# A change to a kernel

A Trainium2 kernel in Tile. Each change is traced through the code before it is run; then its result is given, and at the end why.

## The inputs

From the reference program:

~~~python
D_MODEL = 1024
BATCH = 1
SEQ = 512
DEPTH = 2
HEAD_DIM = 64
NSA_HEADS = 8
NSA_KV_GROUPS = 1
NSA_HPG = NSA_HEADS // NSA_KV_GROUPS
SB_HEADS = 4
SB_HEAD_DIM = 128
ROPE_THETA = 500000.0
ROT_DIM = HEAD_DIM // 4
CMP_BLOCK = 32
CMP_STRIDE = 16
CMP_HIDDEN = 256
SEL_BLOCK = 64
SEL_TOP_N = 8
WINDOW = 512
Q_BLOCK = 128
D_FF = 4 * D_MODEL
RMS_EPS = 1e-6
NSA_W = NSA_HEADS * HEAD_DIM
KV_W = NSA_KV_GROUPS * HEAD_DIM
SB_W = SB_HEADS * SB_HEAD_DIM
IN_W = NSA_W + 6 * KV_W + 3 * NSA_HEADS + 3 * SB_W + 2 * D_MODEL
GRID_W = 64
CTX_LEN = 256
N_MIXERS = 2
D_FF_2 = 4 * D_MODEL
N_MOD = 6
NORM_EPS = 1e-6
MLA_HEADS = 8
MLA_NOPE = 128
MLA_ROPE = 64
MLA_V = 128
MLA_Q_RANK = 384
MLA_KV_RANK = 256
ROPE_BASE = 10000.0
GLA_HEADS = 4
GLA_DK = D_MODEL // 2 // GLA_HEADS
GLA_DV = D_MODEL // GLA_HEADS
GLA_GATE_RANK = 16
GLA_TAU = 16.0
GLA_CHUNK = 64
_drawn_inputs = setup_inputs
def setup_inputs(seed=0):
    out = dict(first_inputs(seed))
    for name, value in second_inputs(seed + 1).items():
        if name != "x":
            out[name + "_2"] = value
    return out
def setup_inputs(seed=0):
    import zlib
    import numpy as np
    out = dict(_drawn_inputs(seed))
    spreads = {}
    factors = {'ctx_2': 2.671,
     'norm_g_2': 5.792,
     'mla_g_q_2': 8.0,
     'mla_g_kv_2': 8.0,
     'gla_b_gate_2': 6.349,
     'gla_g_o_2': 8.0}
    for name, (base, spread) in spreads.items():
        noise = np.random.default_rng([zlib.crc32(name.encode()), seed]).standard_normal(out[name].shape)
        drawn = base * np.exp(spread * noise) if base else spread * noise
        out[name] = jnp.asarray(drawn.astype(out[name].dtype))
    for name, factor in factors.items():
        out[name] = (out[name] * factor).astype(out[name].dtype)
    return out
~~~

## The kernel

This version passes the check below. Parts that the changes do not touch are left out, as marked.

~~~python
import math
from contextlib import ExitStack
from fractions import Fraction
import numpy as np
import concourse.bass as bass
import concourse.tile as tile
from concourse import mybir
from concourse.masks import make_identity
F32 = mybir.dt.float32
F32R = mybir.dt.float32r
I32 = mybir.dt.int32
AF = mybir.ActivationFunctionType
# ... lines 13 to 23 left out
SQK = 12
# ... lines 25 to 35 left out
        self.sl = [slice(a, a + 256) for a in range(0, n, 256)]
        self.all = slice(0, n)
        self.x = self.y = self.ht = self.r = self.acc = None
        self.chain = {}
class Builder:
# ... lines 41 to 51 left out
        self.wp = pool("wp", 2)
# ... lines 53 to 56 left out
        self.mm = pool("mm", 2, space=PSUM)
        self.sp = pool("sp", 4, space=PSUM)
        self.tp = pool("tp", 2, space=PSUM)
    def t(self, pool, shape, dt=F32, tag=None, bufs=None):
        self.n += 1
        kw = {}
        if tag is not None:
            kw["tag"] = tag
        if bufs is not None:
            kw["bufs"] = bufs
        return pool.tile(shape, dt, name=f"{tag or 'c'}_{self.n}", **kw)
    def ps(self, shape=(P, 512), dt=F32, pool=None, tag="mm"):
# ... lines 69 to 91 left out
        S.chain[sl.start] = gen
# ... lines 93 to 99 left out
    def ready(self, S, sl, ahead=True):
# ... lines 101 to 112 left out
    def act(self, out, in_, func, **kw):
# ... lines 114 to 118 left out
        elif func in (AF.Exp, AF.Ln) and self.table is not None:
# ... lines 120 to 128 left out
    def split(self, x, h, l):
        i = self.nc.scalar.copy(h, x).ins
        self.nc.vector.tensor_tensor(l, x, h.bitcast(F32), op=ALU.subtract)
        return i
    def wload(self, ap, both=False, pool=None, raws=(), after=()):
# ... lines 134 to 139 left out
        for a, b in ((0, hk), (hk, kt)):
            if a < b:
# ... lines 142 to 150 left out
                for x in range(a, b, step):
# ... lines 152 to 156 left out
                    e.tensor_tensor(l[:, x:z], raw[:, x - a:z - a], h[:, x:z].bitcast(F32), op=ALU.subtract)
        return h, l
    def wload_turned(self, ap, w):
# ... lines 160 to 163 left out
        h, lo = (o.rearrange("p k (b a e) -> p k b a e", a=2, b=2) for o in w)
        for b in range(2):
            nc.scalar.copy(h[:, :, b], x[:, :, :, b])
            nc.gpsimd.tensor_tensor(lo[:, :, b], x[:, :, :, b], h[:, :, b].bitcast(F32), op=ALU.subtract)
    def mac3(self, ps, wh, wl, mh, ml, first, last):
        nc = self.nc
        nc.tensor.matmul(ps, wh, mh, start=first, stop=False)
        nc.tensor.matmul(ps, wl, mh, start=False, stop=False)
        nc.tensor.matmul(ps, wh, ml, start=False, stop=last)
# ... lines 173 to 175 left out
    def feat_steps(self, out, ht, w, ms, sl, pool=None):
        ps = (self.ps(pool=self.sp, tag="s") if pool else self.ps())[:ms.stop - ms.start, :sl.stop - sl.start]
        out.append(ps)
        kt = len(ht)
        for k in range(kt):
            h, lo = ht[k]
            self.mac3(ps, w[0][:, k, ms], w[1][:, k, ms], h[:, sl], lo[:, sl], k == 0, k == kt - 1)
            yield
    def tok_steps(self, out, ht, w, n, i, pool=None):
        nc = self.nc
        ps = (self.ps(pool=self.sp, tag="s") if pool else self.ps())[:, :n]
        out.append(ps)
        sl = slice(i * P, (i + 1) * P)
        kt = len(ht)
        for k in range(kt):
            h, lo = ht[k]
            nc.tensor.matmul(ps, h[:, sl], w[0][:, k, :n], start=k == 0, stop=False)
            nc.tensor.matmul(ps, h[:, sl], w[1][:, k, :n], start=False, stop=False)
            nc.tensor.matmul(ps, lo[:, sl], w[0][:, k, :n], start=False, stop=k == kt - 1)
# ... lines 195 to 207 left out
        self.act(r, ps, AF.Ln, scale=1.0 / dim, bias=self.eps)
# ... lines 209 to 211 left out
    def inv_rms_cols(self, acc, dim, col, ps=None):
        nc = self.nc
        ps = (self.ps(pool=self.sp, tag="s") if ps is None else ps)[:, :2]
# ... lines 215 to 217 left out
        self.act(col, ps, AF.Ln, scale=1.0 / dim, bias=self.eps)
# ... lines 219 to 221 left out
    def total(self, acc, ps=None, first=True, last=True):
        if ps is None:
            ps = self.ps(pool=self.sp, tag="s")[:, :acc.shape[-1]]
        self.nc.tensor.matmul(ps, self.ones, acc, start=first, stop=last)
# ... lines 226 to 232 left out
    def add_sq(self, acc, x, first, s=None, eng=None):
        nc = self.nc
        if first:
            nc.scalar.activation(acc, x, AF.Square)
        else:
            if s is None:
                s = self.t(self.rp, [P, 256], F32, tag="sq", bufs=1)[:, :x.shape[-1]]
            nc.scalar.activation(s, x, AF.Square)
# ... lines 241 to 251 left out
        S.ht = [self.hpair(S.n) for _ in range(KT)]
    def scratch(self, S, k, sl):
        if S.y is not None:
            return S.y[:, k, sl]
        return self.t(self.tmp, [P, 512], F32, tag="t")[:, :256]
    def sum_sq(self, S, k, sl, ps):
        q = self.scratch(S, k, sl)
        self.nc.scalar.activation(q, S.x[:, k, sl], AF.Square)
        return self.total(q, ps, k == 0, k == KT - 1)
    def prep_plain(self, S, sl, gs, steps):
        nc = self.nc
        ps = None
        for k in steps:
            h, lo = (p[:, sl] for p in S.ht[k])
            x, g = S.x[:, k, sl], gs[:, k:k + 1]
            nc.scalar.activation(h, x, AF.Copy, scale=g)
            nc.vector.scalar_tensor_tensor(lo, x, g, h.bitcast(F32), op0=ALU.mult, op1=ALU.subtract)
# ... lines 269 to 271 left out
    def prep_mod(self, S, sl, gs, sh, steps):
        nc = self.nc
        ps = None
# ... lines 275 to 279 left out
        for k in range(KT):
            h, lo = (p[:, sl] for p in S.ht[k])
# ... lines 282 to 284 left out
            nc.vector.scalar_tensor_tensor(lo, t, sh[:, k:k + 1], h.bitcast(F32), op0=ALU.add, op1=ALU.subtract)
            yield
    def r_cols(self, r, sl, rc, first=0):
# ... lines 288 to 310 left out
        ps = self.ps(pool=self.tp, tag="tp")
# ... lines 312 to 317 left out
        ps = self.ps(pool=self.tp, tag="tp")
# ... lines 319 to 350 left out
        nc.gpsimd.memset(self.visb, 0.0)
        nc.gpsimd.affine_select(out=self.visb, in_=self.visb, pattern=[[P, 4], [-16, 32]], base=-31,
                                channel_multiplier=1, compare_op=ALU.is_ge, fill=-1e30)
        self.vis = self.t(c, [P, 4, 32], F32, tag="vis")
        nc.gpsimd.memset(self.vis, 1.0)
        nc.gpsimd.affine_select(out=self.vis, in_=self.vis, pattern=[[P, 4], [-16, 32]], base=-31,
                                channel_multiplier=1, compare_op=ALU.is_ge, fill=0.0)
        with self.tc.tile_pool(name="vec", bufs=1, reuse_waits="tile") as vp:
            self.rope_tables(vp)
            v2 = self.t(vp, [P, P], F32, tag="v2")
            nc.gpsimd.memset(v2, 0.0)
            row = 0
            self.vrow = {}
            for name, pat in (("ada_b_2", "l (k p) -> (l k) p"), ("mla_g_q_2", "l (k p) -> (l k) p"),
                              ("mla_g_kv_2", "l (k p) -> (l k) p"), ("gla_g_o_2", "l (k p) -> (l k) p"),
                              ("c_2", "l (k p) -> (l k) p"), ("c_ctx_2", "(k p) -> k p")):
                v = self.i[name].rearrange(pat, p=P)
                nc.sync.dma_start(v2[row:row + v.shape[0]], v)
                self.vrow[name] = row
                row += v.shape[0]
            self.g2 = self.t(c, [P, P], F32, tag="g2")
            ps = self.ps(pool=self.tp, tag="tp")
            nc.tensor.transpose(ps[:, :P], v2, self.ident)
            nc.scalar.copy(self.g2, ps[:, :P])
            self.sc = self.t(c, [P, 2, 8], F32, tag="sc")
            e = self.t(vp, [P, 16], F32, tag="silu")
            r0 = self.vrow["c_2"]
            cc = self.g2[:, r0:r0 + 16]
            nc.vector.tensor_scalar(e, cc, -1.0, 80.0, op0=ALU.mult, op1=ALU.min)
            self.act(e, e, AF.Exp)
            nc.vector.tensor_scalar(e, e, 1.0, None, op0=ALU.add)
            nc.vector.reciprocal(e, e)
            nc.vector.tensor_tensor(self.sc.rearrange("p a k -> p (a k)"), cc, e, op=ALU.mult)
    def vcol(self, name, k):
        c = self.vrow[name] + k
        return self.g2[:, c:c + 1]
    def rope_tables(self, vp):
        nc = self.nc
        ang = self.t(vp, [P, 4, 8], F32, tag="ang")
        for j, f in enumerate(ROPE_FREQ):
            nc.vector.tensor_scalar(ang[:, :, j], self.pos, f, None, op0=ALU.mult)
        x = self.t(vp, [P, 3, 4, 8], F32, tag="x3")
        n2 = self.t(vp, [P, 4, 8], F32, tag="n2")
        n1 = self.t(vp, [P, 4, 8], F32, tag="n1")
        tt = self.t(vp, [P, 4, 8], F32, tag="tt")
        big = 1.5 * 2.0 ** 23
        ts, stt = nc.vector.tensor_scalar, nc.vector.scalar_tensor_tensor
        ts(n2, ang, 2.0 ** -20, big, op0=ALU.mult, op1=ALU.add)
        ts(n2, n2, -big, None, op0=ALU.add)
        stt(tt, n2, -(2.0 ** 20), ang, op0=ALU.mult, op1=ALU.add)
        ts(n1, tt, 2.0 ** -10, big, op0=ALU.mult, op1=ALU.add)
        ts(n1, n1, -big, None, op0=ALU.add)
        stt(x[:, 0], n1, -(2.0 ** 10), tt, op0=ALU.mult, op1=ALU.add)
        (a20, b20), (a10, b10) = C20, C10
        ts(x[:, 1], n1, a10, None, op0=ALU.mult)
        ts(x[:, 2], n2, a20, None, op0=ALU.mult)
        xf = x.rearrange("p a b c -> p (a b c)")
        kk = self.t(vp, [P, 96], F32, tag="kk")
        def reduce(v, k):
            ts(k, v, 1.0 / (2 * math.pi), big, op0=ALU.mult, op1=ALU.add)
            ts(k, k, -big, None, op0=ALU.add)
            for piece in TWO_PI:
                stt(v, k, -piece, v, op0=ALU.mult, op1=ALU.add)
        reduce(xf, kk)
        s = self.t(vp, [P, 32], F32, tag="s32")
        nc.vector.tensor_tensor(s, xf[:, 0:32], xf[:, 32:64], op=ALU.add)
        nc.vector.tensor_tensor(s, s, xf[:, 64:96], op=ALU.add)
        stt(s, n1.rearrange("p a b -> p (a b)"), b10, s, op0=ALU.mult, op1=ALU.add)
        stt(s, n2.rearrange("p a b -> p (a b)"), b20, s, op0=ALU.mult, op1=ALU.add)
        reduce(s, kk[:, :32])
        c2 = self.t(vp, [P, 32], F32, tag="c32")
        ts(c2, s, math.pi / 2, -2 * math.pi, op0=ALU.is_gt, op1=ALU.mult)
        stt(c2, s, math.pi / 2, c2, op0=ALU.add, op1=ALU.add)
        lim = 3.1415925
        ts(s, s, lim, -lim, op0=ALU.min, op1=ALU.max)
        ts(c2, c2, lim, -lim, op0=ALU.min, op1=ALU.max)
        self.cos = self.t(self.const, [P, 4, 8], F32, tag="cos")
        self.sin = self.t(self.const, [P, 4, 8], F32, tag="sin")
        self.act(self.sin.rearrange("p a b -> p (a b)"), s, AF.Sin)
        self.act(self.cos.rearrange("p a b -> p (a b)"), c2, AF.Sin)
# ... lines 431 to 449 stand in the diff
            y = S.y[:, m, sl]
            if c == 0:
                nc.scalar.copy(y, ps)
            else:
                nc.vector.tensor_tensor(y, y, ps, op=ALU.add)
            if last:
                self.add_sq(S.acc[:, sl], y, m == 0, None, nc.gpsimd if sl.start and m < KT - 1 else nc.vector)
        w = []
        for u in range(2):
            w.append(self.wload(wv[:, 4 * c:4 * c + 4, u * 512:(u + 1) * 512]))
            if not last:
                for m in range(4):
                    for S, ht in zip(streams, parts):
                        put(S, 4 * u + m, S.all, self.feat_major(ht, w[u], slice(m * P, (m + 1) * P), S.all, m % 2))
                        self.tick()
        if last:
            for S, ht in zip(streams, parts):
                for sl in S.sl:
                    end = tail(S, sl) if tail and sl is S.sl[-1] else None
                    for m in range(KT):
                        ms = slice((m % 4) * P, (m % 4 + 1) * P)
                        put(S, m, sl, self.feat_major(ht, w[m // 4], ms, sl))
                        if m:
                            self.tick(LAST_TICKS[self.stage])
                        if end:
                            next(end)
                    if end:
                        self.settle()
                    self.chain(S, sl, end or finish(S, sl))
    def out_proj(self, w, streams, parts, finish):
        nc = self.nc
        self.stage += 1
        wv = w.rearrange("(k p) n -> p k n", p=P)
        part = dict(zip(streams, parts))
        def group(S, sl, w, m):
            ps = self.feat_major(part[S], w, slice((m % 2) * P, (m % 2 + 1) * P), sl)
            n = sl.stop - sl.start
            nc.scalar.copy(S.y[:, m, sl], ps)
            self.add_sq(S.acc[:, sl], ps, m == 0, self.t(self.tmp, [P, 512], F32, tag="t")[:, :n],
                        nc.gpsimd if m < 4 or sl.start and m < KT - 1 else nc.vector)
        unit = lambda u: self.wload(wv[:, :, u * 256:(u + 1) * 256])
        for u in range(2):
            w = unit(u)
            for m in range(2 * u, 2 * u + 2):
                for S in streams:
                    group(S, S.all, w, m)
        w = [unit(2), unit(3)]
        for S in streams:
            for sl in S.sl:
                for m in range(4, KT):
                    group(S, sl, w[m // 2 - 2], m)
                    if m > 4:
                        self.tick(OUT_TICKS[self.stage])
                self.chain(S, sl, finish(S, sl))
    def out_proj_rest(self, w, S, G, finish):
        nc = self.nc
        self.stage += 1
        wv = w.rearrange("(k p) n -> p k n", p=P)
        wb = self.wload(wv[:, :, 768:1024])
        wa = self.wload(wv[:, 6:8, 0:768])
        for i, sl in enumerate(S.sl):
            for n, m in enumerate((6, 7, 0, 1, 2, 3, 4, 5)):
                y = S.y[:, m, sl]
                if m < 6:
                    ps = self.feat_major(G.parts[6:8], wa, slice(m * P, (m + 1) * P), sl)
                    nc.vector.tensor_tensor(y, ps, G.y[m][i], op=ALU.add)
                else:
                    ps = self.feat_major(G.parts, wb, slice((m - 6) * P, (m - 5) * P), sl)
                    nc.scalar.copy(y, ps)
                self.add_sq(S.acc[:, sl], y, n == 0, self.t(self.tmp, [P, 512], F32, tag="t")[:, :256],
                            nc.gpsimd if n < 4 else nc.vector)
                if n or i:
                    self.tick(OUT_TICKS[self.stage])
            self.chain(S, sl, finish(S, sl))
    def mlp(self, w1, w2, streams, pool, finish, bg=None, tail=None):
        v1 = w1.rearrange("(k p) n -> p k n", p=P)
        v2 = w2.rearrange("(k p) n -> p k n", p=P)
        hid = {}
        def first(c):
            for S in streams:
                nb = 16 if len(streams) == 1 else 12
                hid[c, S] = [(self.t(pool, [P, S.n], F32R, tag=f"hid{S.n}", bufs=nb),
                              self.t(pool, [P, S.n], F32R, tag=f"hid{S.n}", bufs=nb)) for _ in range(4)]
            w = []
            for u in range(2):
                if bg is not None:
                    next(bg, None)
                    next(bg, None)
                w.append(self.wload(v1[:, :, c * 512 + u * 256:c * 512 + (u + 1) * 256], c == 0 and self.stage < 3))
                if c:
                    for m in range(2):
                        for S in streams:
                            part(w, c, S, S.all, 2 * u + m)
            if c == 0:
                for S in streams:
                    for sl in S.sl:
                        self.ready(S, sl)
                        for m in range(4):
                            part(w, c, S, sl, m)
                            self.tick(FIRST_TICKS[self.stage])
# ... lines 550 to 556 stand in the diff
                first(c + 1)
            if bg is not None:
                for _ in range(BG):
                    next(bg, None)
            self.second(v2, c, c == 7, [hid.pop((c, S)) for S in streams], streams, finish, tail)
        if bg is not None:
            for _ in bg:
                pass
    def gn(self, blk, l, i):
        c = blk * 64 + (l * 4 + i) * 8
        return self.g1[:, c:c + 8]
    def load_x(self, S, pool):
        nc = self.nc
        xt = []
        for i in range(4):
            if i == 2:
                self.norm_vectors()
                self.first = self.first_w(0, 512)
            a = self.t(pool, [P, D], F32, tag="xt", bufs=4)
            nc.sync.dma_start(a, self.i["x"][0, i * P:(i + 1) * P, :])
            xt.append(a)
        def steps(sl):
            i0 = sl.start // P
            for k in range(0, KT, 2):
                ps = self.ps(pool=self.tp, tag="tp")
                for kk in range(2):
                    for i in range(2):
                        c = (2 * kk + i) * P
                        nc.tensor.transpose(ps[:, c:c + P], xt[i0 + i][:, (k + kk) * P:(k + kk + 1) * P], self.ident)
                e = nc.scalar.copy if k % 4 else nc.vector.tensor_copy
                e(S.x[:, k:k + 2, sl], ps.rearrange("p (k n) -> p k n", k=2))
                yield k
                yield k + 1
        return steps
    def rope(self, src, dst, i, nh, pool):
        nc = self.nc
        x = src[:, :, 0:16].rearrange("p h (b e) -> p h b e", b=2)
        o = dst[:, :, 0:16].rearrange("p h (b e) -> p h b e", b=2)
        cos = self.cos[:, i, :][:, None, :].to_broadcast([P, nh, 8])
        sin = self.sin[:, i, :][:, None, :].to_broadcast([P, nh, 8])
        a = self.t(pool, [P, nh, 2, 8], F32, tag="ropea")
        b = self.t(pool, [P, nh, 2, 8], F32, tag="ropeb")
        for q in range(2):
            nc.vector.tensor_tensor(a[:, :, q], x[:, :, q], cos, op=ALU.mult)
            nc.vector.tensor_tensor(b[:, :, q], x[:, :, 1 - q], sin, op=ALU.mult)
        nc.vector.tensor_tensor(o[:, :, 0], a[:, :, 0], b[:, :, 0], op=ALU.subtract)
        nc.vector.tensor_tensor(o[:, :, 1], a[:, :, 1], b[:, :, 1], op=ALU.add)
    def first_w(self, l, c):
        w_in = self.i["w_in"][l].rearrange("(k p) n -> p k n", p=P)
        return self.wload(w_in[:, :, c:c + 256], True)
    def nsa_keys(self, l, S, w_in, N, pool, kp, between):
        nc = self.nc
        w0 = self.first or self.first_w(l, 512)
        wq = None if self.first else self.first_w(l, 0)
        self.first = None
        N.kth = self.t(pool, [P, 2, 512], F32R, tag="kth", bufs=1)
        N.ktl = self.t(pool, [P, 2, 512], F32R, tag="ktl", bufs=1)
        N.vsp = self.t(pool, [P, 4, 2, 2, 64], F32R, tag="vsp", bufs=1)
        k2 = self.t(kp, [P, 512], F32, tag="k2", bufs=1)
        v2 = self.t(kp, [P, 512], F32, tag="v2", bufs=1)
        N.gates = self.t(pool, [P, 4, 24], F32, tag="gates", bufs=1)
        N.qf = [self.t(pool, [P, 512], F32, tag="qf", bufs=4) for _ in range(4)]
        rc8 = self.t(pool, [P, 4], F32, tag="rc8", bufs=1)
        rc = S.rc
        kvs = []
        N.next, N.raw = 2, [self.cmp_raw(l, N, n) for n in range(2)]
        def query(w, u, i):
            ps = self.tok_major(S.ht, w, 256, i, u == 0)
            N.last = [nc.scalar.activation(N.qf[i][:, u * 256:(u + 1) * 256], ps, AF.Copy, scale=rc8[:, i:i + 1]).ins]
        def turn_cmp(i):
            sl = slice(i * P, (i + 1) * P)
            pt = self.ps(pool=self.tp, tag="tp")
            nc.tensor.transpose(pt[:, :P], kvs[i][:, 0:P], self.ident)
            o = 1 if i == 0 else 0
            for q, dst in ((0, k2), (64, v2)):
                nc.scalar.copy(dst[0:64, sl], pt[q:q + 64, :P])
                nc.vector.tensor_copy(dst[64:128, i * P - 1 + o:(i + 1) * P - 1], pt[q:q + 64, o:P])
        def keys(i):
            kvf = kvs[i]
            kv4 = kvf[:, 128:384].rearrange("p (t x d) -> p t x d", t=2, x=2)
# ... lines 637 to 641 left out
            self.split(vv, N.vsp[:, i, :, 0], N.vsp[:, i, :, 1])
# ... lines 643 to 648 left out
        def turn_keys(i, kd):
# ... lines 650 to 653 left out
            self.split(pt[:, :256].rearrange("p (t q) -> p t q", t=2), N.kth[:, :, sl], N.ktl[:, :, sl])
        nc.vector.memset(k2[64:128, 511:512], 0.0)
        nc.vector.memset(v2[64:128, 511:512], 0.0)
        for sl in S.sl:
# ... lines 658 to 713 left out
        at = self.turn_blocks(uk, kp)
        ps = self.ps()
# ... lines 716 to 719 left out
        self.split(ps[:, :32], N.kch, N.kcl)
        at = self.turn_blocks(uv, kp)
        at4 = self.t(kp, [P, 2, 4, 32], F32, tag="at4", bufs=1)
        nc.vector.tensor_copy(at4, at[:, :, None, :].to_broadcast([P, 2, 4, 32]))
        ps = self.ps()
# ... lines 725 to 727 left out
        self.split(ps[:, :64], vc[:, 0], vc[:, 1])
# ... lines 729 to 755 left out
    def compress(self, l, kv, src, pet, pool, N):
# ... lines 757 to 764 left out
        self.split(a, st[:, :, 0], st[:, :, 1])
        ps = self.ps(pool=self.sp, tag="s")
# ... lines 767 to 789 left out
        at = self.t(pool, [P, 2, 32], F32, tag="cat", bufs=2)
# ... lines 791 to 795 left out
        tiles = {}
# ... lines 797 to 826 left out
    def q_turned(self, qf, pool, tag):
# ... lines 828 to 830 left out
        self.split(qv, hl[:, :, 0], hl[:, :, 1])
# ... lines 832 to 853 left out
    def nsa_cmp(self, i, N, T, pool):
        nc = self.nc
        ps = self.ps(pool=self.sp, tag="s")
# ... lines 857 to 864 left out
        nc.vector.tensor_tensor(sc, sc, st[:, 0][:, :, None].to_broadcast([P, 8, 32]), op=ALU.subtract)
# ... lines 866 to 878 left out
        self.split(pt[:, :256].rearrange("p (g q) -> p g q", g=2), T.pch, T.pcl)
# ... lines 880 to 912 left out
    def nsa_out(self, i, pr, pp, N, T, outs, pool):
# ... lines 914 to 920 left out
        def turn(j):
# ... lines 922 to 928 left out
            self.split(pt.rearrange("p (t q) -> p t q", t=2), th, tl)
# ... lines 930 to 946 left out
        sl = slice(i * P, (i + 1) * P)
        self.split(o, outs[pr][0][:, sl], outs[pr][1][:, sl])
    def stick_breaking(self, l, S, w_in, extra, before_out, pool):
# ... lines 950 to 954 left out
        def project(u):
            for q, (base, sc) in enumerate(((920, P ** -0.5), (920 + 512, 1.0))):
                w = self.wload(w_in[:, :, base + u * 256:base + (u + 1) * 256])
                for x in range(2):
# ... lines 959 to 963 left out
                    lo = self.t(pool, [P, 512], F32R, tag="sqk", bufs=SQK)
                    self.split(f, h, lo)
                    parts[q, 2 * u + x] = (h, lo)
        def values():
            for u in range(2):
                w = self.wload(w_in[:, :, c0 + u * 256:c0 + (u + 1) * 256])
                for i in range(4):
# ... lines 971 to 975 left out
                    self.split(f, svh[i][:, sl], svl[i][:, sl])
# ... lines 977 to 990 left out
    def sb_weights(self, heads, pool):
        nc = self.nc
        zs, sph, spl, at = {}, {}, {}, {}
        for h, q, k in heads:
            for j in (3, 2, 1, 0):
# ... lines 996 to 1008 left out
                self.split(e, sph[h, j], spl[h, j])
                zs[h, j] = z
                self.fill(2)
        for h, _, _ in heads:
            for j in (3, 2, 1, 0):
# ... lines 1014 to 1025 left out
                self.split(a, ah, al)
# ... lines 1027 to 1029 left out
    def sb_out(self, at, heads, svh, svl, pool):
        outs = []
        for h in heads:
# ... lines 1033 to 1037 left out
            self.ahead = [self.split(po, *outs[-1])]
# ... lines 1039 to 1050 left out
    def hybrid(self, l, S, xd):
# ... lines 1052 to 1080 left out
        with tc.tile_pool(name=f"mid{l}", bufs=1, reuse_waits="tile") as mp:
# ... lines 1082 to 1085 left out
            with tc.tile_pool(name=f"sb{l}", bufs=2, reuse_waits="tile") as pool:
# ... lines 1087 to 1089 left out
                for u, w in enumerate(ws):
                    for m in range(4):
# ... lines 1092 to 1104 left out
                        h, lo = self.hpair()
                        nc.scalar.activation(h, a, AF.Copy, scale=0.5)
                        nc.vector.scalar_tensor_tensor(lo, a, 0.5, h.bitcast(F32), op0=ALU.mult, op1=ALU.subtract)
                        mt.append((h, lo))
                self.reload()
        return mt
    def block1(self):
# ... lines 1112 to 1126 left out
        for sl in L.sl:
            self.chain(L, sl, to_hybrid(0, sl, steps(sl)))
        for l in range(2):
            mt = self.hybrid(l, L, xd[l])
            if l == 1:
                C = Stream(CTX)
# ... lines 1133 to 1164 left out
    def ada(self, l, pool):
# ... lines 1166 to 1172 left out
        def part(acc):
# ... lines 1174 to 1180 left out
            for a, hl in zip(acc, out):
                self.split(a, *hl)
# ... lines 1183 to 1280 left out
    def mla(self, L, C):
        nc, tc = self.nc, self.tc
        od = self.dram.tile([8, P, CTX + SEQ], F32, name="mla_o")
        M = type("M", (), {})()
# ... lines 1285 to 1287 left out
        with ExitStack() as last:
# ... lines 1289 to 1317 left out
            def split_low(S, sl, name, gname, parts, n):
                for k in range(n):
                    c = raw[name, S][:, k, sl]
                    g = self.vcol(gname, k)
                    h, lo = (p[:, sl] for p in parts[S][k])
                    nc.scalar.activation(h, c, AF.Copy, scale=g)
                    nc.vector.scalar_tensor_tensor(lo, c, g, h.bitcast(F32), op0=ALU.mult, op1=ALU.subtract)
                    yield
            def low_rank_r(S, sl, name, dim, r, col, f):
                a = acc[name, S][:, sl]
                o = sl.start // P + (0 if S is C else 2)
# ... lines 1329 to 1332 left out
                if r is not None:
# ... lines 1334 to 1339 left out
            def rotary_key(S, sl, w):
                ps = self.feat_major(S.ht, w, slice(0, 64), sl)
                kr = self.t(rpool, [P, 256], F32, tag="krt", bufs=1)
                if S is C:
# ... lines 1344 to 1349 left out
                self.split(kr, M.kr[S][0][:, sl], M.kr[S][1][:, sl])
# ... lines 1351 to 1379 left out
    def mla_heads(self, M, L, C, od, enter):
# ... lines 1381 to 1405 left out
        def key(x, S, k):
# ... lines 1407 to 1411 left out
            self.split(f, *k[x, S])
# ... lines 1413 to 1418 left out
        def project(hp, pool):
# ... lines 1420 to 1422 left out
            def query(x, S):
# ... lines 1424 to 1426 left out
                self.split(out[0], *q[x, S])
            def rope(S):
# ... lines 1429 to 1431 left out
                if S is L:
# ... lines 1433 to 1435 left out
                for r, o in zip((slice(0, 64), slice(64, 128)), qr[S]):
                    nc.scalar.copy(o[r], src[r])
                    t = slice(64 - r.start, 128 - r.start)
                    nc.vector.tensor_tensor(o[t], src[r], o[r].bitcast(F32), op=ALU.subtract)
            def value(i):
# ... lines 1441 to 1445 left out
                for k in range(2):
                    h, lo = M.kv[S][k]
                    nc.tensor.matmul(p3, h[:, sl], wv[0][:, k], start=k == 0, stop=False)
                    nc.tensor.matmul(p3, h[:, sl], wv[1][:, k], start=False, stop=False)
                    nc.tensor.matmul(p3, lo[:, sl], wv[0][:, k], start=False, stop=k == 1)
                f = self.t(self.tmp, [P, 512], F32, tag="t")[:, :256]
                nc.scalar.activation(f, ps, AF.Copy, scale=M.kc[:, i:i + 1])
                self.split(f, vh[:, i].rearrange("p h d -> p (h d)"), vl[:, i].rearrange("p h d -> p (h d)"))
# ... lines 1454 to 1515 left out
    def mla_soft(self, S, sl, q, k, qr, x, M, L, C, pool):
        nc = self.nc
        keys = ((C, 0), (L, 1)) if S is L else ((C, 0),)
# ... lines 1519 to 1521 left out
        for i in range(2):
            c = sl.start // P + i
            qs = slice(c * P, (c + 1) * P)
            col = M.qc[:, (0 if S is C else 2) + c:(0 if S is C else 2) + c + 1]
# ... lines 1526 to 1537 left out
            if S is L:
# ... lines 1539 to 1544 left out
            if S is L:
# ... lines 1546 to 1550 left out
    def mla_out(self, h, S, sl, pb, head, L, C, od, pool, parts):
# ... lines 1552 to 1554 left out
        nk = (CTX + (SEQ if S is L else 0)) // P
        po = self.ps()[:, :256]
        def turn(j):
# ... lines 1558 to 1563 left out
            self.split(pt, th, tl)
# ... lines 1565 to 1576 left out
        if parts is not None:
            self.split(po, *(p[:, sl] for p in parts))
# ... lines 1579 to 1581 left out
        off = sl.start + (CTX if S is L else 0)
        nc.sync.dma_start(od[h, :, off:off + 256], o)
    def mixed_parts(self, od, n, off, ks=range(KT)):
        out = []
        for k in ks:
            t = self.t(self.tmp, [P, 512], F32, tag="t")[:, :n]
            self.nc.sync.dma_start(t, od[k, :, off:off + n])
            h, lo = self.hpair(n)
            self.split(t, h, lo)
            out.append((h, lo))
# ... lines 1592 to 1597 left out
    def gla_first(self, L, C):
# ... lines 1599 to 1607 left out
        nc.gpsimd.tensor_tensor(w1[1][:, :, :, 0:16], raw, w1[0][:, :, :, 0:16].bitcast(F32), op=ALU.subtract)
# ... lines 1609 to 1613 left out
    def gla(self, L, C, pool, late):
# ... lines 1615 to 1621 left out
        def low_rank(S, sl):
            z = G.z[S][:, sl]
            ps = self.feat_major(S.ht, w1, slice(0, 64), sl)
            for a in range(2):
                r, r2 = slice(32 * a, 32 * a + 16), slice(64 + 32 * a, 64 + 32 * a + 16)
                nc.scalar.copy(z[r], ps[r])
                nc.vector.tensor_tensor(z[r2], ps[r], z[r].bitcast(F32), op=ALU.subtract)
        def head(hd, dense):
# ... lines 1630 to 1633 left out
            def key(S, sl):
                out = []
                yield from self.feat_steps(out, S.ht, wkq, slice(0, P), sl)
                off = 0 if S is C else CTX
# ... lines 1638 to 1642 left out
            def value(i):
# ... lines 1644 to 1646 left out
                self.split(out[0], *J.v[i])
            if dense:
                wkq, wv = first_qk, first_v
                for S, sl in runs:
# ... lines 1651 to 1653 left out
                    if S is L:
                        yield from query(sl)
                    o = sl.start // P + (0 if S is C else 2)
# ... lines 1657 to 1710 left out
        nc.gpsimd.tensor_tensor(G.w2[1], w2r, G.w2[0].bitcast(F32), op=ALU.subtract)
# ... lines 1712 to 1727 left out
    def gla_head(self, hd, J, G, L, C, yd, pool):
# ... lines 1729 to 1733 left out
        def state(a, k, i, S):
# ... lines 1735 to 1738 left out
            if S is None:
# ... lines 1740 to 1744 left out
        def scaled(a, i, S):
            h = self.t(pool, [P, 256], F32R, tag="gsh", bufs=2)
            lo = self.t(pool, [P, 256], F32R, tag="gsl", bufs=2)
            col = ec[i][:, a, 0:1]
            nc.scalar.activation(h, S, AF.Copy, scale=col)
            nc.vector.scalar_tensor_tensor(lo, S, col, h.bitcast(F32), op0=ALU.mult, op1=ALU.subtract)
            return h, lo
        def gates(i, hd=hd):
# ... lines 1753 to 1764 left out
            nc.vector.scalar_tensor_tensor(e, pg, 0.0, e, op0=ALU.min, op1=ALU.subtract)
            gh = self.t(pool, [P, 2, P], F32R, tag="ggh", bufs=2)
            gl = self.t(pool, [P, 2, P], F32R, tag="ggl", bufs=2)
            self.split(e.rearrange("p (a n) -> p a n", a=2), gh, gl)
# ... lines 1769 to 1792 left out
        def turn(i):
# ... lines 1794 to 1797 left out
            if i >= 2:
                xs[i] = pair("gx", 2, (P, 2, P))
                self.split(x, *xs[i])
                qf[i], qb[i] = pair("gqf", 4), pair("gqb", 3)
                self.split(y[:, 0], *qf[i])
                self.split(y[:, 1], *qb[i])
            if i != 2:
                kb[i] = pair("gkb", 2)
                self.split(pt[:, P:2 * P], *kb[i])
            if i != 5:
                kf[i] = pair("gkf", 4)
                self.split(pt[:, 0:P], *kf[i])
        def inside(i):
# ... lines 1811 to 1824 left out
            self.split(m, *a)
# ... lines 1826 to 1833 left out
        S = Sf = None
# ... lines 1835 to 1856 left out
        S = Sf
        ys = {}
        def close(i):
# ... lines 1860 to 1866 left out
            nc.scalar.activation(y, o, AF.Square, accum_out=w)
# ... lines 1868 to 1872 left out
        def put(i):
            c = i - 2
            pt = self.ps(pool=self.tp, tag="tp")
            for x in range(2):
# ... lines 1877 to 1879 left out
                if hd == 3 and c % 2:
                    sl = slice((c - 1) * P, (c + 1) * P)
                    self.split(yt[x][:, sl], *(p[:, sl] for p in G.parts[6 + x]))
# ... lines 1883 to 1900 left out
    def block2(self, L, C, xld):
# ... lines 1902 to 1904 left out
        for l in range(2):
            streams = [L, C] if l == 0 else [L]
            self.leaving = ExitStack()
            xp = self.leaving.enter_context(tc.tile_pool(name=f"ffmx{l}", bufs=1, side="right", reuse_waits="tile"))
            with tc.tile_pool(name=f"ffmh{l}", bufs=1, reuse_waits="tile") as pool:
                for S, xd in zip(streams, (xld if l == 0 else xl1, self.xcd)):
# ... lines 1911 to 1914 left out
                def mid_step(S, sl):
                    m = self.mod[l, 0 if S is L else 1]
                    S.ht = parts[0 if S is L else 1]
                    return self.prep_mod(S, sl, m[:, 4], m[:, 3], self.residual(S, sl, m[:, 2]))
                def end_step(S, sl, l=l):
                    s = 0 if S is L else 1
                    steps = self.residual(S, sl, self.mod[l, s][:, 5])
                    if l == 0:
                        m = self.mod[1, s]
                        yield from self.prep_mod(S, sl, m[:, 1], m[:, 0], steps)
                        if S is L:
# ... lines 1926 to 1928 left out
                if l == 0:
                    self.out_proj(self.i["mla_w_o_2"][0], streams, parts, mid_step)
# ... lines 1931 to 1933 left out
                self.mlp(self.i["mlp_w1_2"][l], self.i["mlp_w2_2"][l], streams, pool, end_step, tail=tail)
# ... lines 1935 to 2056 left out
~~~

## The check

Each version is built for the chip and then run in the instruction-level simulator with its race detector on. The run must end, and the outputs must be finite and agree with the reference within bounds. A version can fail by a data race, a semaphore race, a deadlock, NaN or inf, wrong values, a read of memory that it has not written, or a refusal by the build. The simulator fills memory that was never written with NaN and refuses most reads of bytes that still belong to an earlier tile. Tile gives a tile its slot at its first write; tiles of one tag take their slots in the order in which the code first writes them, while other ready work may be reordered; a deadlock over slots is found when the kernel is built.

## Change 1, to the kernel above

~~~diff
--- before.py
+++ after.py
@@ -431,19 +431,16 @@
         self.reload()
         self.dump("cos", self.cos)
         self.dump("sin", self.sin)
-    def square_parts(self, ps, r, h, lo, quick):
+    def square_parts(self, ps, r, h, lo):
         nc = self.nc
         a = self.t(self.tmp, [P, 512], F32, tag="t")[:, :ps.shape[-1]]
         if r is not None:
             nc.vector.scalar_tensor_tensor(a, ps, 0.0, r, op0=ALU.max, op1=ALU.mult)
+            nc.scalar.activation(ps, a, AF.Square)
         else:
             nc.scalar.activation(a, ps, AF.Relu)
-        nc.scalar.activation(h, a, AF.Square)
-        if quick:
-            nc.scalar.activation(a, a, AF.Square)
-        else:
-            nc.vector.tensor_tensor(a, a, a, op=ALU.mult)
-        nc.vector.tensor_tensor(lo, a, h.bitcast(F32), op=ALU.subtract)
+            nc.vector.scalar_tensor_tensor(ps, ps, 0.0, a, op0=ALU.max, op1=ALU.mult)
+        self.split(ps, h, lo)
     def second(self, wv, c, last, parts, streams, finish, tail):
         nc = self.nc
         def put(S, m, sl, ps):
@@ -550,7 +547,7 @@
         def part(w, c, S, sl, m):
             ps = self.feat_major(S.ht, w[m // 2], slice((m % 2) * P, (m % 2 + 1) * P), sl, c == 0 and m % 2)
             h, lo = hid[c, S][m]
-            self.square_parts(ps, None if S.r is None else S.r[:, sl], h[:, sl], lo[:, sl], c == 0)
+            self.square_parts(ps, None if S.r is None else S.r[:, sl], h[:, sl], lo[:, sl])
         first(0)
         for c in range(8):
             if c < 7:
~~~

### Trace

1. The diff, hunk by hunk.
- The signature of `square_parts` loses `quick`.
- The `r` branch: `a` (tag `t`, SBUF) is still written from `ps` and `r`. A new `nc.scalar.activation(ps, a, AF.Square)` then writes the PSUM tile back.
- The other branch: Relu goes into `a`, then a new VectorE `scalar_tensor_tensor(ps, ps, 0.0, a, ...)` works in place in PSUM.
- The tail: the old writes of `h` and `lo` from `a` become `self.split(ps, h, lo)`, which reads PSUM twice.
- The call in `part` drops `c == 0`. No shapes, tags or slices change. The life of `ps` does change.

2. The call. The printed call site passes four arguments (`ps`, `r`, `h`, `lo`), and the new signature takes four. `quick` is not read anywhere in the new body. Any caller in left-out lines cannot be seen. Nothing fails here.

3. Are the operands legal? `ps` has the default `dt=F32`. The Trainium skill lets ScalarE and VectorE write 4-byte dtypes to PSUM, and allows a VectorE instruction one tensor input from PSUM. `scalar_tensor_tensor(ps, ps, 0.0, a)` has `ps` in PSUM and `a` in SBUF. The subtract in `split` has `x` in PSUM and `h` in SBUF. GpSimd has no part in it. All are legal.

4. Are the values the same? With `r`, `a = max(ps,0)*r` and `ps = a^2`. Without it, `a = relu(ps)` and `ps = max(ps,0)*a`, again the square. Then `h` is the F32R copy and `lo` the remainder, as before. The in-place write has the same pattern as its input, so each element is read before its own place is written. Written-bits are untouched by ScalarE and VectorE, and `feat_steps` opens the next group with `k == 0` as `start`. Values agree.

5. Ordering of the new PSUM accesses. The matmuls, the VectorE or ScalarE read, the write back, the copy and the subtract all name one tile, and Tile puts semaphores on RAW, WAR and WAW dependences, with same-bank pairs of two engines serialized. No race is visible.

6. When is `ps` released now? Before: its only reader was the line writing `a`, so the slot returned once `a` existed, whatever became of `h`. After: `nc.scalar.copy(h, x)` and `tensor_tensor(l, x, ...)` in `split` are its last readers. So a slot of `ps` returns only after `h` and `lo` have slots and are written. Question: can `h` ever have to wait for work that itself needs a `ps` slot?

7. The slots of `h`. In `first(c)`, `nb = 16 if len(streams) == 1 else 12`, tag `f"hid{S.n}"`, four pairs per stream, so 8 tiles per chunk and stream. The loop runs `first(0)`, then for each `c` calls `first(c + 1)` before `second(c)`. With one stream, 16 slots hold chunks `c` and `c+1` entirely. Chunk `c-1` has been consumed by `second(c-1)`, earlier in the code. No cycle arises there.

8. Two streams: `streams = [L, C] if l == 0 else [L]` in `block2`, and `self.mlp(..., streams, ...)` follows. L uses `hid512` and C uses `hid256`, 12 slots each. By hand:
- `first(0)`: each stream writes 8 tiles, so 8 of 12 are taken.
- `first(1)`, u=0, m=0 and 1: four more tiles per stream, 12 of 12 taken.
- `first(1)`, u=1, m=2: the 13th tile of `hid512` and of `hid256` is due.

A slot frees only when every reader of a tile of chunk 0 has finished. Those readers are the matmuls of `second(0)`: `put(S, 4 * u + m, S.all, self.feat_major(ht, w[u], ...))`, with `ht` being all four pairs and all eight output groups reading them. So pair 2 of chunk 1 waits for `second(0)` to read chunk 0 to the end.

9. The PSUM side. In `part`, the last argument is `c == 0 and m % 2`, which is False for c=1. The body of `feat_major` is left out, but `feat_steps` shows the choice: `self.ps(pool=self.sp, tag="s") if pool else self.ps()`, and the default is `tag="mm"`, with `self.mm = pool("mm", 2, space=PSUM)`. The order of first writes under `mm` at c=1, u=1 is:
- (m=2, L) takes slot A. Its matmuls end, `a` is made and `ps` rewritten. Then `scalar.copy(h, ps)` needs the 13th `hid512` slot.
- (m=2, C) takes slot B, and stops the same way at the 13th `hid256` slot.
- (m=3, L) and (m=3, C) need `mm` slots, and neither A nor B returns.
- `second(0)`, u=0, m=0: its pool argument is `m % 2` = 0, so it is also `mm`, and stands behind them in the tag's order.

10. Does any reordering help? Other ready work may be reordered, but tiles of one tag are first written in code order. Even if `second(0)` could overtake, its even groups would find both `mm` slots held. The odd groups use `s` and could run, but the even ones must also read chunk 0 before any `hid` slot frees. So `hid` waits for `second(0)`, `second(0)` waits for `mm`, and `mm` waits for `hid`. The cycle is closed.

11. Would the same count close a cycle in the earlier version? There, `ps` left once `a` was written, so the four groups m=2,3 parked in four `t` tiles instead. The even groups of `second(0)` got their `mm` slots, and `put` for `last` False uses only `S.y` and `ps`, no `t`. The 12 in `nb` therefore rested on `ps` being freed independently of `hid`. The number of `t` slots is in left-out lines. The new code does not need it for the finding, since `mm` alone blocks.

12. Remaining places. `first(0)` with `sp` for odd m: the hid slots are free there, so `ps` drains. The one-stream phase closed in step 7. The added ScalarE Square sits between VectorE work of the same tile and changes only timing.

13. Weighing. Operands, values and ordering hold. The life of `ps` now spans the wait for a `hid` slot, and in the two-stream MLP at `first(1)`, m=2, this makes a slot cycle through `mm` (2), `hid512`/`hid256` (12) and `second(0)`. It does not depend on a schedule, and a slot deadlock is found at the build, before any value is computed. The one reservation is the unseen body of `feat_major`. The forecast is a deadlock.

Verdict before the run: it deadlocks (chance of passing: 6 in 100).

### Result

The version deadlocked.

~~~text
DeadlockException: Deadlock detected!
Tile wh_3925_21923 (needed by I-21927, InstTensorCopy from kernel.py::153) is waiting for a slot of tag 'wh' of pool 'wp' (bufs=2); all of that tag's slots are held by wh_3901_21671, wh_3913_21801.
Tile wraw_3956_22067 (needed by I-22068, InstDMACopy from kernel.py::148) is waiting for a slot of tag 'wraw' of pool 'wp' (bufs=3); all of that tag's slots are held by wraw_3927_21925, wraw_3928_21929, wraw_3955_22063.
Tile hid512_3877_21529 (needed by I-21709, InstTensorCopy from kernel.py::130) is waiting for a slot of tag 'hid512' of pool 'ffmh0' (bufs=12); all of that tag's slots are held by hid512_3817_21014, hid512_3818_21015, hid512_3819_21016, hid512_3820_21017, hid512_3821_21018, hid512_3822_21019, hid512_3823_21020, hid512_3824_21021, hid512_3873_21525, hid512_3874_21526, hid512_3875_21527, hid512_3876_21528.
Tile mm_3909_21741 (needed by I-21742, InstMatmult from kernel.py::170) is waiting for a slot of tag 'mm' of pool 'mm' (bufs=2); all of that tag's slots are held by mm_3905_21681, mm_3907_21711.
Tile hid256_3885_21537 (needed by I-21739, InstTensorCopy from kernel.py::130) is waiting for a slot of tag 'hid256' of pool 'ffmh0' (bufs=12); all of that tag's slots are held by hid256_3825_21022, hid256_3826_21023, hid256_3827_21024, hid256_3828_21025, hid256_3829_21026, hid256_3830_21027, hid256_3831_21028, hid256_3832_21029, hid256_3881_21533, hid256_3882_21534, hid256_3883_21535, hid256_3884_21536.
If the tiles on a line above must be live at the same time, raise bufs= for their tag or give some of them another tag.
  line 2050, in kernel: with tile.TileContext(nc) as tc, ExitStack() as ctx:
~~~

## Trying a fix

Steps 6 to 10 found this. `mm_3909_21741` waits on `mm_3905_21681` and `mm_3907_21711`, whose copies likely include those waiting for `hid512_3877_21529` and `hid256_3885_21537`. One repair is to end the reads of `ps` before any wait for `h`; squaring into `a` does so.

~~~diff
--- before.py
+++ after.py
@@ -437,9 +437,9 @@
         if r is not None:
             nc.vector.scalar_tensor_tensor(a, ps, 0.0, r, op0=ALU.max, op1=ALU.mult)
-            nc.scalar.activation(ps, a, AF.Square)
+            nc.scalar.activation(a, a, AF.Square)
         else:
             nc.scalar.activation(a, ps, AF.Relu)
-            nc.vector.scalar_tensor_tensor(ps, ps, 0.0, a, op0=ALU.max, op1=ALU.mult)
-        self.split(ps, h, lo)
+            nc.vector.scalar_tensor_tensor(a, ps, 0.0, a, op0=ALU.max, op1=ALU.mult)
+        self.split(a, h, lo)
     def second(self, wv, c, last, parts, streams, finish, tail):
         nc = self.nc
~~~

The last reader of `ps` now writes `a`, so an `mm` slot returns whatever `h` waits for, and `second(0)` can free the hid slots. The tile `a` of tag `t` is held until `lo` is written, as in the passing kernel, and no tile or slot is added. The square and its split keep their values. The remaining risk is a cycle through the unseen count of `t` slots, which the earlier version's identical lifetimes make small. Chance of passing: 94 in 100.

The patched version passed the check.

The run confirms that the build no longer deadlocks and that the outputs agree; the patched version was not run on a chip. The patch cures the fault and adds no wait between groups. It gives up both write backs into PSUM, also with one stream, where the trace closed no cycle; the single square, `self.split` and the dropped `quick` stay. The numbers in the message tie the two copies to the `mm` holders: I-21709 lies between `mm_3905_21681` and `mm_3907_21711`, and I-21739 between `mm_3907_21711` and `mm_3909_21741`. Ending the reads of `ps` early is one repair, not the only possible one: enough `hid` slots for two whole chunks would also remove the wait, if they fit, which was not tried.

## Why change 1 failed

The rule comes from the message and the code: the slots of a PSUM tag must not all be held by work waiting for slots that are freed only by later work needing that same PSUM tag. Before the change, `ps` was read only into `a`, and `h` and `lo` were made from `a`, so `ps` left without a `hid` slot. The `wh` and `wraw` lines are likely knock-on: weights of the unfinished groups are never released.

On a chip. The build stops while the instructions are being ordered, so no program exists and nothing reaches a chip.

The trace in hindsight. Steps 6, 8 and 9 decided it and hold: the longer life of `ps`, the 8 + 4 = 12 count, and the two `mm` slots. The message bears out the counts, including four chunk-1 tiles per stream among the holders. Step 9's reading of the left-out `feat_major` agrees with the names of the `mm` holders. Step 10 left out the weight slots: `wh_3925_21923` also waits, so the odd groups that it says "could run" are likely limited to weights already loaded. Step 11's parking in `t` tiles rests on a left-out slot count. The patched version holds `a` in the same way, and it builds.

To carry over. When a change makes a PSUM tile the source of a later write instead of an SBUF copy, check whether that write's destination can be waiting for a slot that only later work on the same PSUM tag frees, and whether such waits can hold every slot of the tag. Count this for each stream count that sets `bufs`.
